# A change to a kernel

A Trainium2 kernel in raw Bass. Each change is traced through the code before it is run; then its result is given, and at the end why.

## The inputs

From the reference program:

~~~python
D_MODEL = 1024
BATCH = 1
SEQ = 2048
DEPTH = 1
DEC_BATCH = 8
DEC_SEQ = 4
PAST_LEN = 8192
PAGE_SIZE = 128
PLE_DIM = 256
EPS = 1e-6
A_HEADS = 4
A_DQK = 128
A_DV = 256
A_QK = A_HEADS * A_DQK
A_WIDTH = A_HEADS * A_DV
CONV_W = 4
CHUNK = 64
FORGET_BIAS = 3.0
B_HEADS = 8
B_KV = 2
B_HD = 128
B_WIDTH = B_HEADS * B_HD
IDX_HEADS = 8
IDX_DIM = 64
TOPK_MAX = 256
Q_BLOCK = 128
IN_SPLITS = (
    ('a_q', A_QK), ('a_k', A_QK), ('a_v', A_WIDTH), ('a_i', A_HEADS), ('a_f', A_HEADS),
    ('a_o', A_WIDTH), ('a_z', A_WIDTH),
    ('b_q', B_WIDTH), ('b_k', B_KV * B_HD), ('b_v', B_KV * B_HD), ('b_iq', IDX_HEADS * IDX_DIM),
    ('b_ik', IDX_DIM), ('b_iw', IDX_HEADS), ('b_z', B_WIDTH),
    ('g_a', D_MODEL), ('g_b', D_MODEL),
)
IN_COLS = sum(n for _, n in IN_SPLITS)
kernel_name = 'hybrid_mlstm_dsa_parallel_decode_step'
~~~

The reference program's inputs, by name, type and shape:

~~~text
x_prompt: float32 [1, 2048, 1024]
x_sample: float32 [8, 4, 1024]
cache_k: float32 [1, 640, 128, 2, 128]
cache_v: float32 [1, 640, 128, 2, 128]
cache_idx_k: float32 [1, 640, 128, 64]
page_table: int32 [8, 64]
state_C: float32 [1, 8, 4, 256, 128]
state_n: float32 [1, 8, 4, 128]
state_m: float32 [1, 8, 4]
state_conv: float32 [1, 8, 3, 1024]
p_prompt: float32 [1, 1, 2048, 256]
p_sample: float32 [1, 8, 4, 256]
w_in: float32 [1, 1024, 9296]
conv_w: float32 [1, 4, 1024]
conv_b: float32 [1, 1024]
if_bias: float32 [1, 8]
norm_a: float32 [1, 1024]
w_a_proj: float32 [1, 1024, 1024]
w_b_proj: float32 [1, 1024, 1024]
w_out: float32 [1, 1024, 1024]
norm_pre: float32 [1, 1024]
norm_post: float32 [1, 1024]
w_ple: float32 [1, 256, 1024]
w_ple_gate: float32 [1, 1024, 1024]
~~~

## The kernel

This version passes the check below. Parts that the changes do not touch are left out, as marked.

~~~python
import math
from contextlib import ExitStack
import concourse.bass as bass
from concourse import mybir
F32 = mybir.dt.float32
BF16 = mybir.dt.bfloat16
I32 = mybir.dt.int32
U32 = mybir.dt.uint32
ALU = mybir.AluOpType
ACT = mybir.ActivationFunctionType
AX_X = mybir.AxisListType.X
P = 128
# ... lines 13 to 16 left out
DB, DT = 8, 4
SR = DB * DT
# ... lines 19 to 23 left out
AH, DQK, DV = 4, 128, 256
# ... lines 25 to 79 left out
        e for (n, g), (before, inside) in turns.items()
        for e in [("norm", t) for t in before] + [("prod", n, g, inside)]]
def transposed_projection_phase(nc, c, d):
    with ExitStack() as ctx:
# ... lines 84 to 184 left out
        def _(sp):
# ... lines 186 to 231 left out
            for b in range(DB):
# ... lines 233 to 255 left out
            sp.wait_ge(raw_stored, 16 * (DB + 1))
# ... lines 257 to 263 left out
        def _(pool):
# ... lines 265 to 277 left out
            def store(j, p, conv, warm):
# ... lines 279 to 286 left out
                pool.dma_start(d["first"][:, bass.ds(n, 1), :], src[:, 0:P].unsqueeze(1)).then_inc(stored[p], 16)
# ... lines 288 to 290 left out
            def weight_sums(x):
# ... lines 292 to 294 left out
                else:
                    pool.wait_ge(small_mm, G)
                    pool.wait_ge(raw_t, 1)
                    pool.wait_ge(raw_stored, 16 * (DB + 1))
# ... lines 299 to 541 left out
        def _(dve):
# ... lines 543 to 554 left out
            def columns(n):
                rows = norm_rows(n)
                for h in range(2):
                    u = 2 * n + h
                    dve.wait_ge(x_turned, u + 1)
                    nc.vector.tensor_tensor(c["xnT"][:, 4 * h:4 * h + 4, n * P:n * P + rows],
                                            pt[:, u % 3, :].rearrange("p (k r) -> p k r", k=4)[:, :, 0:rows],
                                            gcol[:, 4 * h:4 * h + 4].unsqueeze(2).to_broadcast([P, 4, rows]), ALU.mult
# ... lines 563 to 718 left out
    after = dict(zip(order[0::2], order[1::2]))
# ... lines 720 to 1215 left out
def sample_events():
    at = {}
    step = FIRST_SAMPLE_STEP
    for r in range(SR):
        at[step + 2 * r], at[step + 2 * r + 1] = ("K", r), ("C", r)
# ... lines 1221 to 1263 left out
def prompt_mixing_phase(nc, c, d, first, load_first, inputs, load_inputs, load_memory, early):
    with ExitStack() as ctx:
# ... lines 1266 to 1273 left out
        C, w1 = inputs[0], first[0]
        memory, weights = C[:, :, :, :, :].rearrange("p b h x e -> p (b h x e)"), w1[:, :, :].rearrange("p k n -> p (k n)")
# ... lines 1276 to 1321 left out
        qk_loaded, v_loaded, g_loaded, a_loaded = ([sem(f"{n}_loaded{p}") for p in range(2)] for n in ("memory_qk", "memory_v", "decay", "a"))
# ... lines 1323 to 1354 left out
        def load_decay(eng, i):
            if i == 0:
                eng.dma_start(gb[0][:, :, :].rearrange("p h q -> p (h q)"), d["g_first"].to_broadcast([P, AH * P])
# ... lines 1358 to 1360 left out
            eng.dma_start(gb[i % 2][:, :, :], d["g_scr"][0:1, :, rows].to_broadcast([P, AH, P])).then_inc(g_loaded[i % 2], 16)
# ... lines 1362 to 1431 left out
        def _(pool):
# ... lines 1433 to 1441 left out
            def mask_decay(i):
                p = i % 2
                pool.wait_ge(g_loaded[p], 16 * (i // 2 + 1))
                nc.gpsimd.tensor_tensor(gb[p][:, :, :], gb[p][:, :, :],
                                        c["future"][:, :].unsqueeze(1).to_broadcast([P, AH, P]), ALU.add).then_inc(gb_ready, 1)
# ... lines 1447 to 1484 left out
        def _(pe):
# ... lines 1486 to 1516 left out
            def memory_half(e):
# ... lines 1518 to 1520 left out
                for y in range(2):
                    hh = 2 * x + y
                    if kind == "M2":
                        stands, moves = aqk[p][:, 0, hh, :], cT[:, hh, :]
                    else:
                        stands, moves = (sd if kind == "M3" else kw)[:, hh, :], av[p][:, hh, :]
                    ins = mm(slot[:, s, 512 * y:512 * y + DV1], stands, moves, start=True, stop=True)
                ins.then_inc(slot_mm, 1)
            for e in events:
# ... lines 1530 to 1555 left out
                elif kind == "C":
# ... lines 1557 to 1603 left out
                elif kind == "M1":
                    pe.wait_ge(qk_loaded[p], 16 * (i // 2 + 1))
                    s = take_slot(e)
                    for hh in range(AH):
                        ins = mm(slot[:, s, hh * P:(hh + 1) * P], aqk[p][:, 1, hh, :], aqk[p][:, 0, hh, :], start=True, stop=True)
                    ins.then_inc(slot_mm, 1)
                    s = take_bank(e)
                    for hh in range(AH):
                        ins = turn(pg[:, s, hh * P:(hh + 1) * P], aqk[p][:, 1, hh, :], c["ident"][:, :])
                    ins.then_inc(turned, 1)
                elif kind == "L":
# ... lines 1615 to 1617 left out
                    for hh in (2 * i, 2 * i + 1):
                        for x in range(2):
                            ins = turn(slot[:, s, (hh % 2 * 2 + x) * P:(hh % 2 * 2 + x + 1) * P], cT[:, hh, x * P:(x + 1) * P],
# ... lines 1621 to 1644 left out
        def copy_k(act, i):
# ... lines 1646 to 1649 left out
            for hh in range(AH):
                ins = nc.scalar.activation(kw[:, hh, :], pg[:, n % 2, hh * P:(hh + 1) * P], ACT.Copy, scale=c["ws"][:, i, hh:hh + 1])
            ins.then_inc(bank_free[n % 2], 1)
        @block.scalar
        def _(act):
# ... lines 1655 to 1657 left out
            for e in events:
# ... lines 1659 to 1694 left out
                elif kind == "M1":
# ... lines 1696 to 1699 left out
                    for hh in range(AH):
                        ins = nc.scalar.activation(dmat[:, hh, :], gb[p][:, hh, :], ACT.Exp, bias=c["a"][:, i, hh:hh + 1])
# ... lines 1702 to 1721 left out
                elif kind == "Q":
# ... lines 1723 to 1725 left out
                    for hh in range(AH):
                        ins = nc.scalar.activation(inter[:, hh, 0:DV], h[:, hh, 0:DV], ACT.Square, scale=den[:, 2, hh:hh + 1],
                                                   accum_out=den[:, 3, hh:hh + 1])
# ... lines 1729 to 1732 left out
        def _(dve):
# ... lines 1734 to 1749 left out
            for e in events:
# ... lines 1751 to 1789 left out
                elif kind == "C":
                    dve.wait_ge(s_score, i + 1)
                    bank = pb[:, :].rearrange("p (k s) -> p k s", k=KV)
                    other = sx[:, :, 0:TOPK] if i else c["sbias"][:, 0:TOPK].unsqueeze(1).to_broadcast([P, KV, TOPK])
# ... lines 1794 to 1798 left out
                elif kind == "W" and i == 0:
                    dve.wait_ge(st.sem, st["new"])
                    nc.vector.tensor_tensor(sx[:, :, TOPK:TOPK + SR], pb[:, 0:KV * SR].rearrange("p (k s) -> p k s", k=KV),
                                            c["sbias"][:, TOPK:TOPK + SR].unsqueeze(1).to_broadcast([P, KV, SR]), ALU.add
# ... lines 1803 to 1853 left out
                elif kind == "M4":
                    s = slot_filled(dve, e)
                    for y in range(2):
                        hh = 2 * e[2] + y
                        ins = nc.vector.scalar_tensor_tensor(cT[:, hh, :], cT[:, hh, :], c["wp"][:, i, hh:hh + 1],
# ... lines 1859 to 1861 left out
                elif kind == "Y":
# ... lines 1863 to 1867 left out
                    for hh in range(AH):
                        nc.vector.tensor_scalar(ya[:, hh, :], h[:, hh, 0:DV], den[:, 0, hh:hh + 1], None, ALU.mult
                                                ).then_inc(ya_ready, 1)
GATHERS = DB // 2
# ... lines 1872 to 1874 left out
def sample_index_operands(nc, ctx):
    o = {}
    for name, shape, dt in (("pages0", [P, PAGE * ID], F32), ("pages1", [P, PAGE * ID], F32), ("ptab", [P, GATHERS], I32), ("halves", [P, 2, GATHERS], U32),
                            ("iqd", [P, DB, 2, IH, DT], F32), ("w2", [P, GATHERS, 2, 32], F32), ("ik", [ID, SR], F32)):
# ... lines 1879 to 1888 left out
def sample_index_projection_phase(nc, c, d, o):
    with ExitStack() as ctx:
# ... lines 1891 to 1959 left out
        def _(dve):
# ... lines 1961 to 1970 left out
            nc.vector.tensor_tensor(xT[:, :, :], px[:, :, :], gcol[:, :].unsqueeze(2).to_broadcast([P, KT, SR]), ALU.mult
# ... lines 1972 to 1987 left out
            for b in range(2):
                nc.vector.tensor_tensor(iwx[:, b, :, :, :], zk[:, ID:ID + IH].unsqueeze(1).unsqueeze(3).to_broadcast([SR, 2, IH, DT]),
                                        member[:, DT * b:DT * b + DT].unsqueeze(1).unsqueeze(2).to_broadcast([SR, 2, IH, DT]),
# ... lines 1991 to 2194 left out
def sample_selection(nc, c, d, sb, sem, bank):
# ... lines 2196 to 2213 left out
    bm = sb("bm", [SR, DB])
# ... lines 2215 to 2223 left out
    def load(sp):
        sp.dma_start(score[:, 0:SEG_PAST], d["ss_scr"][:, :, 0:SEG_PAST].rearrange("s r k -> (s r) k")).then_inc(loaded, 16)
        sp.dma_start(score[3 * SR:P, SEG_PAST:SEG], d["ss_scr"][3, :, SEG_PAST:SEG]).then_inc(loaded, 16)
        for s in range(4):
            sp.dma_start(ptab[SR * s:SR * (s + 1), :],
                         d["page_table"][:, SEG_PAGES * s:SEG_PAGES * (s + 1)].unsqueeze(1).to_broadcast([DB, DT, SEG_PAGES])
# ... lines 2230 to 2251 left out
    def finish(dve, middle, between):
# ... lines 2253 to 2257 left out
        for q in range(TOPK // ONE):
            cols = slice(ONE * q, ONE * q + ONE)
            link(nc.vector.tensor_tensor(one[:, :, :], pfl[:, 0, cols].unsqueeze(2).to_broadcast(shape),
                                         iota[:, :].unsqueeze(1).to_broadcast(shape), ALU.is_equal))
            link(nc.vector.tensor_tensor(one[:, :, :], one[:, :, :], ptf[:, :].unsqueeze(1).to_broadcast(shape), ALU.mult))
# ... lines 2263 to 2274 left out
    def places(dve):
# ... lines 2276 to 2287 left out
        link(nc.vector.tensor_tensor(bnew, bm[:, :].unsqueeze(2).to_broadcast([SR, DB, DT]),
                                     seln[:, :].unsqueeze(1).to_broadcast([SR, DB, DT]), ALU.mult))
        link(nc.vector.tensor_scalar(bnew, bnew, -1.0, -NEG, ALU.add, ALU.mult))
        nc.vector.tensor_copy(expand[:, :, :], c["ident"][0:SR, 0:SR].unsqueeze(2).to_broadcast([SR, SR, 4])
# ... lines 2292 to 2306 left out
def sample_memory_inputs(nc, c, d, ctx):
    sb = lambda name, shape, dt=F32: ctx.enter_context(nc.sbuf_tensor("sm_" + name, shape, dt))
    sem = phase_semaphores(nc, ctx, "sample_memory_inputs")
    C = sb("C", [P, DB, AH, 2, P])
# ... lines 2311 to 2315 left out
    def load(sp):
        sp.dma_start(qk[:, :, :, :], d["qt"][0:8, :, SEQ:ROWS].rearrange("(a t) p s -> p a t s", a=2)).then_inc(loaded, 16)
        for h in range(AH):
            sp.dma_start(vr[SR * h:SR * h + SR, 0:DV], d["r"][SEQ:ROWS, DV * h:DV * h + DV]).then_inc(loaded, 16)
            sp.dma_start(m0[DB * h:DB * h + DB, :], d["state_m"][0][:, h:h + 1]).then_inc(loaded, 16)
            sp.dma_start(n32[DB * h:DB * h + DB, :], d["state_n"][0][:, h, :]).then_inc(loaded, 16)
    def load_memory(sp):
        for b in range(DB):
            sp.dma_start(C[:, b, :, :, :], d["state_C"][0, b].rearrange("h (x p) e -> p h x e", p=P)).then_inc(c_loaded, 16)
    return (C, qk, vr, m0, n32, loaded, c_loaded), load, load_memory
def sample_memory_phase(nc, c, d, inputs, first, early):
    with ExitStack() as ctx:
# ... lines 2328 to 2337 left out
        tsel, bsel, bm = sb("tsel", [P, DT]), sb("bsel", [P, SR]), sb("bm", [P, DB])
        spread, row = sb("spread", [P, 4, DT]), sb("row", [P, 4])
        wpb, nT, qn = sb("wpb", [P, SR]), sb("nT", [P, SR]), sb("qn", [P, SR])
        qz = sb("qz", [P, AH, DB * EW])
        dm, sd = sb("dm", [P, P]), sb("sd", [P, P])
        kw, kwz = sb("kw", [P, P]), sb("kwz", [P, DB, P])
# ... lines 2344 to 2349 left out
        zb = [zb0] + [sb(f"zb{x}", [P, ZK, TW])[:, :, :] for x in range(1, QUARTERS)]
# ... lines 2351 to 2353 left out
        C, qk, vr, m0, n32, loaded, c_loaded = inputs
# ... lines 2355 to 2361 left out
        t = Steps(sem("tensor_steps"), "pairs", "decay", "small0", "small2", "intra")
        c_turned, c_used = sem("memory_turned"), sem("memory_used")
        c_scalar, c_vector = sem("memory_out_scalar"), sem("memory_out_vector")
        decayed = sem("memory_decayed")
        upd_mm, upd_done = sem("update_mm"), sem("update_done")
        yb_loaded, z_mult, z_sig, yb_ready = (sem(n) for n in ("yb_loaded", "z_mult", "z_sig", "yb_ready"))
        zb_loaded = [sem(f"zb_loaded{x}") for x in range(QUARTERS)]
# ... lines 2369 to 2374 left out
        def _(sp):
# ... lines 2376 to 2382 left out
            for x in range(1, QUARTERS):
                load_zb(x)
            sp.wait_ge(v.sem, v["m"])
            for hh in range(AH):
                sp.dma_start(d["o_m_sample"][0][:, hh:hh + 1], mt[DB * hh:DB * hh + DB, DT - 1:DT]).then_inc(stored, 16)
            sp.wait_ge(v.sem, v["n"])
            for hh in range(AH):
                sp.dma_start(d["o_n_sample"][0][:, hh, :], n32[DB * hh:DB * hh + DB, :]).then_inc(stored, 16)
            def store_state(n):
                half, x = divmod(n, 2)
                sp.wait_ge(upd_done, AH * (n + 1))
                sp.dma_start(d["o_C_sample"][0, 4 * half:4 * half + 4, :, x * P:(x + 1) * P, :].rearrange("b h p e -> p (b h) e"),
                             C[:, 4 * half:4 * half + 4, :, x, :].rearrange("p b h e -> p (b h) e")).then_inc(stored, 16)
# ... lines 2396 to 2399 left out
            for hh in range(AH):
                sp.dma_start(d["y"][SEQ:ROWS, DV * hh:DV * hh + DV], ya[SR * hh:SR * hh + SR, :]).then_inc(stored, 16)
            store_state(3)
        @block.gpsimd
        def _(pool):
# ... lines 2405 to 2408 left out
                                    pattern=[[-DT, SR], [0, DT]], channel_multiplier=1).then_inc(g.sem, g.step("fut1"))
            pool.wait_ge(g.sem, g["fut1"])
            nc.gpsimd.affine_select(out=fut[:, :, :], in_=fut[:, :, :], compare_op=ALU.is_ge, fill=NEG, base=0,
                                    pattern=[[DT, SR], [1, DT]], channel_multiplier=-1).then_inc(g.sem, g.step("fut2"))
            nc.gpsimd.memset(vr[:, DV:DV + 1], 1.0).then_inc(g.sem, g.step("one"))
            pool.wait_ge(yb_loaded, 16)
            for x in range(QUARTERS):
                y = yb[:, ZK * x:ZK * x + ZK, :]
                pool.wait_ge(zb_loaded[x], 16)
                nc.gpsimd.tensor_tensor(y, y, zb[x], ALU.mult).then_inc(z_mult, 1)
            for x in range(QUARTERS):
                y = yb[:, ZK * x:ZK * x + ZK, :]
                pool.wait_ge(z_sig, x + 1)
                pool.wait_ge(z_mult, x + 1)
                nc.gpsimd.tensor_tensor(y, y, zb[x], ALU.mult).then_inc(yb_ready, 1)
            pool.wait_ge(wb_loaded, 16)
            for pair in range(COLUMN_PAIRS):
                lo = 2 * P * pair
                nc.gpsimd.tensor_tensor(w1[:, 0:4, lo + P:lo + 2 * P], w1[:, 0:4, lo:lo + P], w1[:, 0:4, lo + P:lo + 2 * P], ALU.subtract
                                        ).then_inc(first_sums, 1)
            pool.wait_ge(yb_ready, QUARTERS)
            nc.gpsimd.tensor_tensor(yb[:, 0:4, TG:TW], yb[:, 0:4, TG:TW], yb[:, 0:4, 0:TG], ALU.subtract).then_inc(first_sums, 1)
            pool.wait_ge(first_sums, COLUMN_PAIRS + 1)
        @block.vector
        def _(dve):
            def step(ins, name):
                ins.then_inc(v.sem, v.step(name))
                dve.wait_ge(v.sem, v[name])
            nc.vector.memset(one4[:, :], 1.0)
            step(nc.vector.memset(ones[:, :], 1.0), "ones")
            nc.vector.tensor_copy(ex[:, :, :], id32.unsqueeze(2).to_broadcast([SR, SR, DT])).then_inc(v.sem, v.step("ex"))
            dve.wait_ge(loaded, MEMORY_INPUTS)
            dve.wait_ge(g.sem, g["qz0"])
            nc.vector.tensor_copy(qz[:, :, :].rearrange("p h (b w) -> p h b w", b=DB)[:, :, :, 0:DT],
                                  qk[:, 0, :, :].rearrange("p h (b t) -> p h b t", b=DB)).then_inc(v.sem, v.step("qz"))
            nc.vector.tensor_tensor_scan(mt[:, :], c["lfs"][:, :], c["gis"][:, :], m0[:, 0:1], ALU.add, ALU.max
                                         ).then_inc(v.sem, v.step("m"))
            step(nc.vector.tensor_tensor_scan(bt[:, :], one4[:, :], c["lfs"][:, :], 0.0, ALU.mult, ALU.add), "b")
            step(nc.vector.tensor_tensor(gt[:, :], bt[:, :], mt[:, :], ALU.subtract), "g")
            step(nc.vector.tensor_tensor(args[:, 0:DT], c["gis"][:, :], bt[:, :], ALU.subtract), "am")
            last = gt[:, DT - 1:DT]
            nc.vector.tensor_scalar(args[:, DT:2 * DT], args[:, 0:DT], last, None, ALU.add).then_inc(v.sem, v.step("ws"))
            nc.vector.tensor_scalar(args[:, 2 * DT:3 * DT], gt[:, :], m0[:, 0:1], None, ALU.add).then_inc(v.sem, v.step("wi"))
            nc.vector.tensor_scalar(args[:, 3 * DT:4 * DT], mt[:, :], -1.0, None, ALU.mult).then_inc(v.sem, v.step("em"))
            nc.vector.tensor_tensor(args[:, 4 * DT:4 * DT + 1], last, m0[:, 0:1], ALU.add).then_inc(v.sem, v.step("wp"))
            nc.vector.tensor_tensor(ge[:, :, :], id32.unsqueeze(2).to_broadcast([SR, SR, DT]),
                                    gt[:, :].unsqueeze(1).to_broadcast([SR, SR, DT]), ALU.mult).then_inc(v.sem, v.step("ge"))
            nc.vector.reduce_sum(tsel[:, :], id128.rearrange("p (x t) -> p t x", t=DT), AX_X).then_inc(v.sem, v.step("tsel"))
            step(nc.vector.reduce_sum(bsel[:, :], id128.rearrange("p (x t) -> p x t", t=DT), AX_X), "bsel")
            nc.vector.reduce_sum(bm[:, :], bsel[:, :].rearrange("p (h b) -> p b h", b=DB), AX_X).then_inc(v.sem, v.step("bm"))
            dve.wait_ge(a.sem, a["exp"])
            step(nc.vector.tensor_scalar(dw[:, :], id32, args[:, 4 * DT:4 * DT + 1], None, ALU.mult), "dw")
            def copy_tile(b):
                dve.wait_ge(c_turned, 2 * b + 2)
                if b >= 2:
                    dve.wait_ge(c_used, b - 1)
                nc.vector.tensor_copy(cT[b % 2][:, 2:4, :], pc[:, b % 2, 1, :].rearrange("p (h e) -> p h e", h=2)).then_inc(c_vector, 1)
            dve.wait_ge(t.sem, t["small0"])
            step(nc.vector.tensor_tensor(spread[:, :, :], pu[0][:, 0:16].rearrange("p (k t) -> p k t", k=4),
                                         tsel[:, :].unsqueeze(1).to_broadcast([P, 4, DT]), ALU.mult), "spread")
            step(nc.vector.reduce_sum(row[:, :], spread[:, :, :], AX_X), "row")
            nc.vector.tensor_copy(wpb[:, :], pu[0][:, 16:48])
            step(nc.vector.tensor_copy(nT[:, :], pu[0][:, 48:80]), "small0")
            def spread_keys(half):
                bs = slice(4 * half, 4 * half + 4)
                step(nc.vector.tensor_tensor(kwz[:, bs, :], kw[:, :].unsqueeze(1).to_broadcast([P, 4, P]),
                                             bm[:, bs].unsqueeze(2).to_broadcast([P, 4, P]), ALU.mult), f"kwz{half}")
            dve.wait_ge(a.sem, a["kw"])
            step(nc.vector.tensor_tensor(sd[:, :], pu[1][:, 128:256], dm[:, :], ALU.mult), "sd")
            spread_keys(0)
            copy_tile(2)
            copy_tile(3)
            spread_keys(1)
            dve.wait_ge(t.sem, t["small2"])
            step(nc.vector.tensor_tensor(qn[:, :], pu[0][:, 80:112], bsel[:, :], ALU.mult), "qn")
            nc.vector.scalar_tensor_tensor(n32[:, :], n32[:, :], args[:, 4 * DT:4 * DT + 1], pu[0][0:SR, 128:256], ALU.mult, ALU.add
                                           ).then_inc(v.sem, v.step("n"))
            step(nc.vector.reduce_sum(den[:, 0:1], qn[:, :], AX_X), "qnr")
            copy_tile(4)
            def update(u):
# ... lines 2489 to 2496 stand in the diff
            step(nc.vector.scalar_tensor_tensor(den[:, 1:2], den[:, 0:1], row[:, 2:3], intra[:, DV:DV + 1], ALU.mult, ALU.add), "den0")
            step(nc.vector.scalar_tensor_tensor(den[:, 2:3], den[:, 1:2], -1.0, den[:, 1:2], ALU.mult, ALU.max), "den1")
            step(nc.vector.tensor_tensor(den[:, 3:4], den[:, 2:3], row[:, 3:4], ALU.max), "den2")
            step(nc.vector.reciprocal(den[:, 4:5], den[:, 3:4]), "den3")
            for u in (0, 1):
                update(u)
            copy_tile(5)
            for u in (2, 3):
                update(u)
            copy_tile(6)
            for u in (4, 5):
                update(u)
            copy_tile(7)
            for u in (6, 7):
                update(u)
# ... lines 2512 to 2522 stand in the diff
            step(nc.vector.reciprocal(den[:, 0:1], den[:, 7:8]), "rms")
            step(nc.vector.tensor_tensor(den[:, 1:2], den[:, 0:1], den[:, 4:5], ALU.mult), "rr")
            step(nc.vector.tensor_scalar(ya[:, 0:P], h[:, 0:P], den[:, 1:2], None, ALU.mult), "ya")
            for u in range(10, 16):
                update(u)
        @block.scalar
        def _(act):
            def step(ins, name):
                ins.then_inc(a.sem, a.step(name))
            def copy_tile(b, half):
                act.wait_ge(c_turned, 2 * b + 1 + half)
                if b >= 2:
                    act.wait_ge(c_used, b - 1)
                nc.scalar.copy(cT[b % 2][:, 2 * half:2 * half + 2, :], pc[:, b % 2, half, :].rearrange("p (h e) -> p h e", h=2)
                               ).then_inc(c_scalar, 1)
# ... lines 2538 to 2545 stand in the diff
            copy_tile(0, 1)
            act.wait_ge(v.sem, v["wp"])
            step(nc.scalar.activation(args[:, DT:4 * DT + 1], args[:, DT:4 * DT + 1], ACT.Exp), "exp")
            copy_tile(1, 0)
            copy_tile(1, 1)
            act.wait_ge(t.sem, t["decay"])
            act.wait_ge(v.sem, v["small0"])
            step(nc.scalar.activation(dm[:, :], pu[1][:, 0:P], ACT.Exp, bias=row[:, 0:1]), "dm")
            step(nc.scalar.activation(kw[:, :], pu[1][:, 256:384], ACT.Copy, scale=row[:, 1:2]), "kw")
# ... lines 2555 to 2572 stand in the diff
            act.wait_ge(a.sem, a["sq"])
            step(nc.scalar.activation(den[:, 7:8], den[:, 6:7], ACT.Sqrt, scale=1.0 / DV, bias=c["eps"][:, 0:1]), "rt")
            act.wait_ge(v.sem, v["rr"])
            step(nc.scalar.activation(ya[:, P:DV], h[:, P:DV], ACT.Copy, scale=den[:, 1:2]), "ya")
        @block.tensor
        def _(pe):
            copied_scalar = lambda b: 2 * (b + 1) if b < BOTH else 2 * BOTH + b + 1 - BOTH
            def wait_copied(b):
                pe.wait_ge(c_scalar, copied_scalar(b))
                if b >= BOTH:
                    pe.wait_ge(c_vector, b + 1 - BOTH)
            def turn(b):
                if b >= 2:
                    wait_copied(b - 2)
                for half in range(2):
                    for y in range(2):
                        for x in range(2):
                            ins = nc.tensor.transpose(pc[:, b % 2, half, (2 * y + x) * P:(2 * y + x + 1) * P], C[:, b, 2 * half + y, x, :],
                                                      id128)
                    ins.then_inc(c_turned, 1)
            def carried(b):
                wait_copied(b)
                for hh in range(AH):
                    ins = nc.tensor.matmul(pi[SR * hh:SR * hh + SR, 0:DV], qz[:, hh, SR * b:SR * b + SR], cT[b % 2][:, hh, :],
                                           start=b == 0, stop=b == DB - 1)
                ins.then_inc(c_used, 1)
            keys, queries = qk[:, 1, :, :].rearrange("p h s -> p (h s)"), qk[:, 0, :, :].rearrange("p h s -> p (h s)")
            def pairs():
                nc.tensor.matmul(pu[1][:, 128:256], keys, queries, start=True, stop=True)
                nc.tensor.transpose(pu[1][:, 256:384], keys, id128).then_inc(t.sem, t.step("pairs"))
            def decays():
                pe.wait_ge(v.sem, v["ge"])
                pe.wait_ge(g.sem, g["fut2"])
                nc.tensor.matmul(pu[1][:, 0:P], ones[:, :], ge[:, :, :].rearrange("p x t -> p (x t)"), start=True, stop=False)
                nc.tensor.matmul(pu[1][:, 0:P], id128, fut[:, :, :].rearrange("p x t -> p (x t)"), start=False, stop=True
                                 ).then_inc(t.sem, t.step("decay"))
            def spread_rows():
                pe.wait_ge(v.sem, v["dw"])
                nc.tensor.matmul(pu[0][:, 0:16], ex[:, :, :].rearrange("p x t -> p (x t)"), args[:, 0:16], start=True, stop=True)
                nc.tensor.matmul(pu[0][:, 16:48], ones[:, :], dw[:, :], start=True, stop=True)
                nc.tensor.transpose(pu[0][:, 48:80], n32[:, :], id32).then_inc(t.sem, t.step("small0"))
            def normalisers():
                pe.wait_ge(v.sem, v["small0"])
                pe.wait_ge(a.sem, a["kw"])
                nc.tensor.matmul(pu[0][:, 80:112], queries, nT[:, :], start=True, stop=True)
                nc.tensor.matmul(pu[0][0:SR, 128:256], bsel[:, :], kw[:, :], start=True, stop=True).then_inc(t.sem, t.step("small2"))
            def within():
                pe.wait_ge(v.sem, v["sd"])
                pe.wait_ge(g.sem, g["one"])
                nc.tensor.matmul(pn[:, 0:DV + 1], sd[:, :], vr[:, :], start=True, stop=True).then_inc(t.sem, t.step("intra"))
            def update(u):
                half, x, hh = u // 8, u // 4 % 2, u % 4
                if u < 2:
                    pe.wait_ge(v.sem, v["qnr"])
                else:
                    pe.wait_ge(upd_done, u - 1)
                rows = slice(SR * hh, SR * hh + SR)
                nc.tensor.matmul(pu[u % 2][:, :], vr[rows, x * P:(x + 1) * P], kwz[rows, 4 * half:4 * half + 4, :].rearrange("p b e -> p (b e)"),
                                 start=True, stop=True).then_inc(upd_mm, 1)
            pe.wait_ge(loaded, MEMORY_INPUTS)
            pe.wait_ge(c_loaded, 16 * DB)
            turn(0)
            pairs()
            turn(1)
            decays()
            pe.wait_ge(v.sem, v["qz"])
            carried(0)
            spread_rows()
            turn(2)
            carried(1)
            normalisers()
            turn(3)
            carried(2)
            within()
            turn(4)
            carried(3)
            for b in range(5, DB):
                update(2 * b - 10)
                turn(b)
                update(2 * b - 9)
                carried(b - 1)
            update(6)
            carried(DB - 1)
            for u in range(7, 16):
                update(u)
def first_weights(nc, c, d, ctx):
    sem = phase_semaphores(nc, ctx, "first_weights")
    w1 = ctx.enter_context(nc.sbuf_tensor("out_w1", [P, KT, D], F32))
# ... lines 2661 to 2667 left out
ZK = 2
QUARTERS = KT // ZK
# ... lines 2670 to 2681 left out
def merge_events():
# ... lines 2683 to 2686 left out
    for u in range(UNITS):
# ... lines 2688 to 2690 left out
        for j in range(PRODUCTS):
# ... lines 2692 to 2698 left out
            elif g + 1 < PASSES:
                if k in gate_at:
                    events.append(("gate", g + 1, *gate_at[k]))
# ... lines 2702 to 2744 left out
def output_phase(nc, c, d, first, early):
    with ExitStack() as ctx:
# ... lines 2747 to 2850 left out
        def _(sp):
# ... lines 2852 to 2865 left out
            def load_zb(g, x):
                n = QUARTERS * (g - 1) + x
# ... lines 2868 to 2877 left out
            for g in range(PASSES):
                for t in range(PIECES * g + 2, min(PIECES * (g + 1) + 2, TURNS)):
                    load_piece(t)
                if g + 1 < PASSES:
                    load_yb(g + 1)
                    for quarter in range(QUARTERS):
# ... lines 2884 to 2908 left out
            sp.dma_start(npost[:, :], d["norm_post"][0:1, :].to_broadcast([P, D])).then_inc(npost_loaded, 16)
# ... lines 2910 to 2913 left out
            for c4 in range(4):
                strip, cols = slice(SR * c4, SR * c4 + SR), slice(PLE * c4, PLE * (c4 + 1))
                sp.dma_start(xs[strip, :], d["x_sample"].rearrange("b t c -> (b t) c")[:, cols]).then_inc(sample_loaded, 16)
                sp.dma_start(npost_s[strip, :], d["norm_post"][0:1, cols].to_broadcast([SR, PLE])).then_inc(sample_loaded, 16)
# ... lines 2918 to 2933 left out
        def _(pool):
# ... lines 2935 to 2954 left out
            def piece_gate(t):
                gate = gy[t % 2][:, :, :]
                pool.wait_ge(zs_ready, t + 1)
                nc.gpsimd.tensor_tensor(gate, gate, zs[:, :, :], ALU.mult).then_inc(gate_step, 1)
                pool.wait_ge(go_ready, t + 1)
                pool.wait_ge(gate_step, 2 * t + 1)
                nc.gpsimd.tensor_tensor(gate, gate, go[t % 2][:, :, :], ALU.mult).then_inc(gate_step, 1)
# ... lines 2962 to 3012 left out
        def _(pe):
            for kind, e, *more in events:
# ... lines 3015 to 3022 left out
                elif kind == "prod":
# ... lines 3024 to 3026 left out
                    if j == 0 and pair == 0:
                        if branch:
                            pe.wait_ge(yT_ready, 2 * PIECES * (g + 1))
                        elif g:
                            pe.wait_ge(yb_ready, QUARTERS * g)
# ... lines 3032 to 3144 left out
        def _(act):
# ... lines 3146 to 3170 left out
            for kind, e, *more in events:
                if kind == "turn" and e + 1 < TURNS:
                    piece_gates(e + 1)
                elif kind == "gate":
                    quarter, second = more
                    if not second:
                        n = QUARTERS * (e - 1) + quarter
# ... lines 3178 to 3251 left out
        def _(dve):
# ... lines 3253 to 3289 left out
            def terms(g, branch, part):
                b11, b12, b21, b22 = token_blocks(branch)
                t, base = token_sums[branch], terms_done(g, branch) - 3
                if part == 0:
                    if branch:
                        dve.wait_ge(yT_ready, 2 * PIECES * (g + 1))
                    else:
                        dve.wait_ge(yb_ready, QUARTERS * g)
# ... lines 3298 to 3308 left out
            for kind, e, *more in events:
# ... lines 3310 to 3320 left out
                elif kind == "gate":
                    quarter, second = more
                    y, n = yb[:, ZK * quarter:ZK * quarter + ZK, :], QUARTERS * (e - 1) + quarter
# ... lines 3324 to 3424 left out
def program(nc, d):
    allocate(nc, d)
    with ExitStack() as top:
# ... lines 3428 to 3435 left out
        with ExitStack() as proj:
# ... lines 3437 to 3447 left out
            with ExitStack() as turned:
                c["wt"] = [turned.enter_context(nc.sbuf_tensor(f"wt{p}", [P, KT, P], F32)) for p in range(2)]
                c["us"] = turned.enter_context(nc.sbuf_tensor("us", [P, KT, DB, 7], F32))
# ... lines 3451 to 3471 left out
OUTS = [("y_prompt", (1, SEQ, D)), ("y_sample", (DB, DT, D)),
# ... lines 3473 to 3475 left out
        ("o_k_sample", (1, DB, DT, KV, HD)), ("o_v_sample", (1, DB, DT, KV, HD)), ("o_ik_sample", (1, DB, DT, ID)),
        ("o_C_sample", (1, DB, AH, DV, DQK)), ("o_n_sample", (1, DB, AH, DQK)), ("o_m_sample", (1, DB, AH)),
        ("o_conv_sample", (1, DB, 3, D))]
# ... lines 3479 to 3494 left out
~~~

## The check

Each version is built for the chip and then run in the instruction-level simulator with its race detector on. The run must end, and the outputs must be finite and agree with the reference within bounds. A version can fail by a data race, a semaphore race, a deadlock, NaN or inf, wrong values, a read of memory that it has not written, or a refusal by the build. The simulator fills memory that was never written with NaN and refuses most reads of bytes that still belong to an earlier tile.

## Change 1, to the kernel above

~~~diff
--- before.py
+++ after.py
@@ -2489,8 +2489,7 @@
                 half, x, hh = u // 8, u // 4 % 2, u % 4
                 bs = slice(4 * half, 4 * half + 4)
                 dve.wait_ge(upd_mm, u + 1)
-                if half == 0:
-                    dve.wait_ge(decayed, 4 * (hh + 1))
+                dve.wait_ge(decayed, 4 * (AH * half + hh + 1))
                 nc.vector.tensor_tensor(C[:, bs, hh, x, :], C[:, bs, hh, x, :], pu[u % 2][:, :].rearrange("p (b e) -> p b e", b=4),
                                         ALU.add).then_inc(upd_done, 1)
             dve.wait_ge(a.sem, a["intra"])
@@ -2512,11 +2511,6 @@
             dve.wait_ge(c_used, DB)
             step(nc.vector.tensor_scalar(den[:, 5:6], row[:, 2:3], 1.0, None, ALU.mult), "den4")
             step(nc.vector.scalar_tensor_tensor(h[:, :], pi[:, 0:DV], den[:, 5:6], intra[:, 0:DV], ALU.mult, ALU.add), "h")
-            for x in range(2):
-                state = C[:, 4:8, :, x, :]
-                ins = nc.vector.tensor_tensor(state, state, wpb[:, :].rearrange("p (h b) -> p b h", b=DB)[:, 4:8, :].unsqueeze(3)
-                                              .to_broadcast([P, 4, AH, P]), ALU.mult).then_inc(decayed, 1)
-            dve.wait_ge(decayed, 4 * AH + 2)
             for u in range(8, 10):
                 update(u)
             dve.wait_ge(a.sem, a["rt"])
@@ -2538,8 +2532,8 @@
             def gate(x):
                 act.wait_ge(z_mult, x + 1)
                 nc.scalar.activation(zb[x], zb[x], ACT.Sigmoid).then_inc(z_sig, 1)
-            def decay(hh):
-                for b in range(4):
+            def decay(half, hh):
+                for b in range(4 * half, 4 * half + 4):
                     at = DB * hh + b
                     nc.scalar.activation(C[:, b, hh, :, :], C[:, b, hh, :, :], ACT.Copy, scale=wpb[:, at:at + 1]).then_inc(decayed, 1)
             copy_tile(0, 0)
@@ -2555,18 +2549,22 @@
             copy_tile(2, 0)
             copy_tile(3, 0)
             act.wait_ge(c_turned, 8)
-            decay(0)
+            decay(0, 0)
             copy_tile(4, 0)
-            decay(1)
+            decay(0, 1)
             act.wait_ge(t.sem, t["intra"])
             step(nc.scalar.copy(intra[:, :], pn[:, 0:DV + 1]), "intra")
             copy_tile(5, 0)
-            decay(2)
+            decay(0, 2)
             copy_tile(6, 0)
-            decay(3)
+            decay(0, 3)
+            gate(0)
+            gate(1)
             copy_tile(7, 0)
-            for x in range(QUARTERS):
+            for x in range(2, QUARTERS):
                 gate(x)
+            for hh in range(AH):
+                decay(1, hh)
             nc.scalar.activation(root[:, :], c["eps"][0:SR, 0:1], ACT.Sqrt)
             act.wait_ge(v.sem, v["h"])
             step(nc.scalar.activation(junk[:, :], h[:, :], ACT.Square, scale=den[:, 4:5], accum_out=den[:, 6:7]), "sq")
~~~

### Trace

1. The diff, hunk by hunk.
 - DVE `update(u)`: the conditional wait on `decayed` becomes unconditional, with threshold `4 * (AH * half + hh + 1)`.
 - DVE, after "h": two multiplies of `C[:, 4:8, :, x, :]` by `wpb` go, with their two `decayed` increments and `dve.wait_ge(decayed, 4 * AH + 2)`.
 - ACT `decay`: gains `half` and covers batches `4*half` to `4*half+3`.
 - ACT schedule: the first four calls become `decay(0, hh)`; `gate(0)` and `gate(1)` move before `copy_tile(7, 0)`; `decay(1, 0..3)` is added after `gate(3)`.
 - Touched: `C`, `wpb`, `zb`, and the semaphores `decayed`, `z_mult`, `z_sig`. No shape or allocation changes.

2. Do the `decayed` counts agree? Each `decay(half, hh)` issues 4 activations with one increment each. Half 0 ends at 4, 8, 12, 16 and half 1 at 20, 24, 28, 32. `update(0)` waits for 4, as before. `update(7)` (half 0, x=1, hh=3) waits for 16. `update(8)` (half 1, hh=0) waits for 20, `update(11)` for 32, `update(12)` for 20 again, already met, and `update(15)` for 32. The total is 32, and ACT is now the only incrementer. Each threshold is exactly the completion of the four activations for its hh, both x included, because one activation covers `C[:, b, hh, :, :]`. The Trainium skill's page on TensorE calls ACT strict FIFO, so a count of 20 belongs to `decay(1, 0)`. The counts are consistent.

3. Is the arithmetic the same? The removed DVE multiply used `wpb` viewed as (h b), so column `DB*h + b`. The new code uses `at = DB * hh + b` with b from 4 to 7, so columns 4 to 7 for hh=0 and 28 to 31 for hh=3, inside the 32 columns of `wpb`. A `[P, 1]` fp32 scale on an SBUF activation is legal; `decay(0, hh)` has the same form with b from 0 to 3. `wpb` is written just before the DVE step "small0", and ACT has run `act.wait_ge(v.sem, v["small0"])` before any decay. The values would be right.

4. Can the new order of waits deadlock? ACT needs `z_mult` 1 and 2 before `copy_tile(7, 0)`. Pool's first loop increments `z_mult` after `yb_loaded` and `zb_loaded[x]` only and waits for no `z_sig` there; its earlier waits shown are its own `g.sem`. On SP, `load_zb(1..3)` precedes the `v["m"]` wait. The body of `load_zb`, and where quarter 0 is loaded, are left out, so no cycle can be read from the print. `update(8)` on DVE stands after "h" and waits for 20. ACT reaches `decay(1, 0)` before its own wait for "h", so neither holds the other. No printed line forms a cycle.

5. Are the update writes ordered against the new decays? `update(8)` reads and writes `C[:, 4:8, 0, 0, :]` after `decayed >= 20`; `update(12)` does x=1 after the same count. The stores of the second half wait for `upd_done`, as `store_state` shows with `AH * (n + 1)`: 12 and 16 for n=2 and 3. Those accesses are ordered.

6. The remaining readers of `C[:, 4:8]` are the PE transposes. `turn(b)` reads `C[:, b, 2 * half + y, x, :]`; half 0 covers hh 0 and 1, half 1 covers hh 2 and 3, and each half ends in one `c_turned` increment. So `turn(7)` half 0 brings 15 and half 1 brings 16. Does ACT know of 16 before it overwrites batch 7?

7. ACT's waits on `c_turned`: `copy_tile(b, half)` waits for `2 * b + 1 + half`. For b=4, 5, 6 with half 0 that is 9, 11, 13, and `copy_tile(7, 0)` waits for 15. The explicit `act.wait_ge(c_turned, 8)` sits before `decay(0, 0)`, because `copy_tile(3, 0)` only gave 7. No matching wait for 16 stands before `decay(1, 0)`. By batch:
 - batches 4, 5 and 6: 15 implies 10, 12 and 14, so all their transposes are done.
 - batch 7, hh 0 and 1: 15 covers them, so `decay(1, 0)` and `decay(1, 1)` are ordered.
 - batch 7, hh 2 and 3: the read finishes at 16. `decay(1, 2)` and `decay(1, 3)` write exactly `C[:, 7, 2, :, :]` and `C[:, 7, 3, :, :]`.

8. Does another edge reach ACT? `copy_tile(7, 0)` also waits for `c_used >= 6`, which is `carried(5)`, issued by PE in the b=6 trip. The b=7 trip is `update(4)`, `turn(7)`, `update(5)`, `carried(6)`, so `carried(5)` precedes `turn(7)`. `gate(2)` and `gate(3)` wait for `z_mult` 3 and 4, set by Pool after DMA loads; no printed Pool wait names PE or DVE at that point. DVE does wait for 16 in its `copy_tile(7)`, but ACT next waits on DVE at `v["h"]`, which comes after the decays. Program order on ACT says nothing about PE: the skill's overview describes the engines as parallel processors that synchronize only through semaphores.

9. Did the removed code hold this order? The DVE multiplies stood after `dve.wait_ge(c_used, DB)`, and `carried(7)` follows `turn(7)` on PE; DVE's own `copy_tile(7)` had also waited for 16. Moving the multiply to ACT left both waits behind. The earlier half kept its order through the explicit wait for 8.

10. Might two gates and two decays of delay make this safe? In time, half 1 of `turn(7)` is only four transposes behind the count of 15, so the values would probably come out right. A delay is not an order, however, and the check runs a race detector.

11. `gate(0)` and `gate(1)` touch only `zb[0]` and `zb[1]`, each after `z_mult >= x + 1`; Pool's second use waits for `z_sig >= x + 1`, and the gate order 0, 1, 2, 3 is kept. That move closes.

12. Weighing: counts, values and gates hold, with unseen load lines as the only reservation. The PE read of `C[:, 7, 2:4]` against ACT's `decay(1, 2)` and `decay(1, 3)` has no ordering semaphore on any schedule the printed lines allow. The forecast is a data race in SBUF, reported on `C` between the transposes of `turn(7)` half 1 and the activations of `decay(1, 2)` or `decay(1, 3)`.

Verdict before the run: it fails with a data race (chance of passing: 6 in 100).

### Result

The version failed with a data race.

~~~text
RaceCondition: Single-core race (core 0)
WRITE(sm_C) without proper synchronization with prior op READ(sm_C) which is PE instruction #6526, but this WRITE is only synchronized with PE instructions through #6525.
Prior Instruction I-24165 :  PE Matmult out=[dt.float32@sm_pc_set+1536:[[2048, 128], [1, 128]]] in=[dt.float32@ident_set:[[128, 128], [1, 128]], dt.float32@sm_C_set+7680:[[8192, 128], [1, 128]]] start_tensor_calc=True stop_tensor_calc=True is_transpose=True tile_size=(128, 128) tile_position=(0, 0) 
Current Instruction I-24017 : ACT Activation out=[dt.float32@sm_C_set+7680:[[8192, 128], [1, 256]]] in=[dt.float32@sm_C_set+7680:[[8192, 128], [1, 256]], 0, dt.float32@sm_wpb_set+23:[[32, 128], [1, 1]], 0] func=ActivationFunctionType.Copy  update:S[sample_memory_memory_decayed]++1
~~~

## Trying a fix

Step 7 found it. Offset 7680 is `C[:, 7, 2, 0, :]` (7 * 1024 + 2 * 256) and `sm_wpb_set+23` is `8 * 2 + 7`: `decay(1, 2)` against `turn(7)` half 1, PE #6526. ACT needs `c_turned` at 16 before the half-1 decays.

~~~diff
--- before.py
+++ after.py
@@ -2564,4 +2564,5 @@
             for x in range(2, QUARTERS):
                 gate(x)
+            act.wait_ge(c_turned, 2 * DB)
             for hh in range(AH):
                 decay(1, hh)
~~~

The count of 16 is posted by the last transpose of `turn(7)`, so every read of `C[:, 4:8]` precedes the half-1 decays. Before `turn(7)`, PE needs updates and copies that rest only on half-0 decays and earlier ACT work, so no cycle appears. The `decayed` thresholds stay exact. The left-out load lines and `zb0` are the remaining risk from the moved gates, and it looks small. Chance of passing: 93 in 100.

The patched version passed the check.

The run confirms that the wait for 16 removes the race and that the moved gates neither hang nor spoil the values in the simulator; the patched version was not run on a chip. It cures the fault. "every read of `C[:, 4:8]`" is false: only the transposes come before the decays, while updates and stores read later. Given up is the overlap of `decay(1, 0)` and `decay(1, 1)` with half 1 of `turn(7)`; a wait before `decay(1, 2)` would keep it.

## Why change 1 failed

An in-place write on another engine must be ordered after the last transpose that reads the old state, for example by a wait on that transpose's increment or on a later matmul's. The rule comes from the message and from the Trainium skill's architecture overview: engines are ordered only by semaphores. Before the change, `dve.wait_ge(c_used, DB)` protected the half-1 multiply, since `carried(7)` follows `turn(7)`. A chip has no such order either, so an overtaking decay would feed scaled state to the transpose; how often is not run.

The trace in hindsight. The real cause was reached. Steps 6 and 7 decided it, and step 8 rightly excluded `c_used`. The message names the first of the two decays forecast. Step 9 holds too: both DVE waits stayed behind when the multiply moved.

Step 4 rested partly on the unprinted `load_zb`. The patched version, which differs by one wait, settles in the simulator that its gate order neither hangs nor gives wrong values. Step 10's view of the likely values is not run.

To carry over. When an in-place write moves from one engine to another, list the waits that stood before it on the old engine and check that the waits before it on the new engine cover every reader of the old data, down to the final half of the last batch.
